# A change to a kernel

A Trainium2 kernel in raw Bass. Each change is traced through the code before it is run; then its result is given, and at the end why.

## The inputs

From the reference program:

~~~python
D_MODEL = 2048
BATCH = 1
SEQ = 256
DEPTH = 2
HEAD_DIM = 64
ATTN_WIDTH = D_MODEL // 2
N_Q_HEADS = ATTN_WIDTH // HEAD_DIM
N_KV_HEADS = N_Q_HEADS // 4
Q_PER_KV = N_Q_HEADS // N_KV_HEADS
KV_WIDTH = N_KV_HEADS * HEAD_DIM
WINDOW = 128
ATTN_BLOCK = 128
SSM_WIDTH = D_MODEL - ATTN_WIDTH
SSM_HEAD_DIM = 64
SSM_HEADS = SSM_WIDTH // SSM_HEAD_DIM
SSM_GROUPS = 4
HEADS_PER_GROUP = SSM_HEADS // SSM_GROUPS
D_STATE = 128
CONV_WIDTH = 4
CHUNK = 128
CONV_CH = SSM_WIDTH + 2 * SSM_GROUPS * D_STATE
MIX_WIDTH = ATTN_WIDTH + SSM_WIDTH
SPLIT_SIZES = (ATTN_WIDTH, KV_WIDTH, KV_WIDTH, SSM_WIDTH, CONV_CH, SSM_HEADS)
IN_PROJ_WIDTH = sum(SPLIT_SIZES)
SPLIT_POINTS = tuple(int(s) for s in np.cumsum(SPLIT_SIZES)[:-1])
D_FF = ((8 * D_MODEL // 3 + 255) // 256) * 256
EPS = 1e-6
DT_MIN = 0.001
DT_MAX = 0.1
kernel_name = 'hybrid_swa_sink_mamba2_parallel_heads'
_drawn_inputs = setup_inputs
def setup_inputs(seed: int = 0) -> dict:
    key = jax.random.key(seed)
    ks = jax.random.split(key, 20)
    f32 = jnp.float32
    def nrm(k, shape, scale):
        return jax.random.normal(k, shape, f32) * scale
    log_dt = jax.random.uniform(ks[9], (DEPTH, SSM_HEADS), f32,
                                float(np.log(DT_MIN)), float(np.log(DT_MAX)))
    dt0 = jnp.exp(log_dt)
    dt_bias = dt0 + jnp.log(-jnp.expm1(-dt0))
    return {
        'x': nrm(ks[0], (BATCH, SEQ, D_MODEL), 1.0),
        'attn_norm_w': 1.0 + nrm(ks[1], (DEPTH, D_MODEL), 0.02),
        'w_in': nrm(ks[2], (DEPTH, D_MODEL, IN_PROJ_WIDTH), D_MODEL ** -0.5),
        'q_norm_w': 1.0 + nrm(ks[3], (DEPTH, HEAD_DIM), 0.02),
        'k_norm_w': 1.0 + nrm(ks[4], (DEPTH, HEAD_DIM), 0.02),
        'sinks': nrm(ks[5], (DEPTH, N_Q_HEADS), 0.5),
        'conv_w': nrm(ks[6], (DEPTH, CONV_WIDTH, CONV_CH), CONV_WIDTH ** -0.5),
        'conv_b': nrm(ks[7], (DEPTH, CONV_CH), 0.02),
        'dt_bias': dt_bias,
        'a_log': jnp.log(jax.random.uniform(ks[8], (DEPTH, SSM_HEADS), f32, 1.0, 16.0)),
        'd_skip': 1.0 + nrm(ks[10], (DEPTH, SSM_HEADS), 0.1),
        'ssm_norm_w': 1.0 + nrm(ks[11], (DEPTH, SSM_WIDTH), 0.02),
        'w_out': nrm(ks[12], (DEPTH, MIX_WIDTH, D_MODEL), MIX_WIDTH ** -0.5),
        'ffn_norm_w': 1.0 + nrm(ks[13], (DEPTH, D_MODEL), 0.02),
        'w_gate': nrm(ks[14], (DEPTH, D_MODEL, D_FF), D_MODEL ** -0.5),
        'w_up': nrm(ks[15], (DEPTH, D_MODEL, D_FF), D_MODEL ** -0.5),
        'w_down': nrm(ks[16], (DEPTH, D_FF, D_MODEL), D_FF ** -0.5),
    }
def setup_inputs(seed=0):
    import zlib
    import numpy as np
    out = dict(_drawn_inputs(seed))
    spreads = {}
    factors = {'q_norm_w': 8.0,
     'k_norm_w': 8.0,
     'sinks': 87.978,
     'ssm_norm_w': 3.326,
     'ffn_norm_w': 3.181}
    for name, (base, spread) in spreads.items():
        noise = np.random.default_rng([zlib.crc32(name.encode()), seed]).standard_normal(out[name].shape)
        drawn = base * np.exp(spread * noise) if base else spread * noise
        out[name] = __import__('jax').numpy.asarray(drawn.astype(out[name].dtype))
    for name, factor in factors.items():
        out[name] = (out[name] * factor).astype(out[name].dtype)
    return out
~~~

## The kernel

This version passes the check below. Parts that the changes do not touch are left out, as marked.

~~~python
import math
from contextlib import ExitStack
import concourse.bass as bass
from concourse import mybir
ALU = mybir.AluOpType
ACT = mybir.ActivationFunctionType
F32 = mybir.dt.float32
F32R = mybir.dt.float32r
BF16 = mybir.dt.bfloat16
AX_X = mybir.AxisListType.X
P = 128
N = 512
HEAD = 64
Q_PER_KV = 4
CONV_W = 4
EPS = 1e-6
NEG = -1.0e30
RING = 4
WARM = 12
LEAD = 3
B_, C_ = 2, 3
def hybrid_decoder(nc, x, attn_norm_w, w_in, q_norm_w, k_norm_w, sinks, conv_w, conv_b, dt_bias, a_log,
                   d_skip, ssm_norm_w, w_out, ffn_norm_w, w_gate, w_up, w_down, out):
    DEPTH, D, _ = w_in.shape
    T = x.shape[1] // P
    TOK = T * P
    KT = D // P
    HQ = sinks.shape[1]
    HKV = HQ // Q_PER_KV
    HS = dt_bias.shape[1]
    GROUPS = 4
    HPG = HS // GROUPS
    GW = HPG * HEAD
    FF = w_gate.shape[2]
    FCH = FF // N
    DCH = D // N
    CT = N // P
    PPG = KT // 2
    assert T == 2 and KT == 16 and HQ == 16 and HS == 16 and FF == FCH * N and PPG % RING == 0
    KV_COL = HQ * HEAD
    Z_COL = KV_COL + 2 * HKV * HEAD
    XBC_COL = Z_COL + HS * HEAD
    DT_COL = XBC_COL + conv_b.shape[1]
    IN_COLS = [XBC_COL + N * j for j in range(4)] + [KV_COL, 0, N, Z_COL, Z_COL + N]
    G_IN = len(IN_COLS)
    OUT_ROWS = [0, 2, 4, 8, 10, 6, 12, 14]
    P_OUT = G_IN * PPG
    P_FF = P_OUT + DCH * PPG
    FT = FF // P
    PER_FF = 2 * PPG
    P_DOWN = P_FF + FCH * PER_FF
    DOWN = FT // 2
    PAIRS = P_DOWN + DCH * DOWN
    ALL = DEPTH * PAIRS
    GROUPS_ALL = G_IN + DCH + 2 * FCH + DCH
    def bank_of(layer, idx):
        return 2 * ((layer * GROUPS_ALL + idx) % 2)
    def in_bank(layer, g):
        return bank_of(layer, g)
    def out_bank(layer, n):
        return bank_of(layer, G_IN + n)
    def gate_bank(layer, c):
        return bank_of(layer, G_IN + DCH + 2 * c)
    def up_bank(layer, c):
        return bank_of(layer, G_IN + DCH + 2 * c + 1)
    def down_bank(layer, n):
        return bank_of(layer, G_IN + DCH + 2 * FCH + n)
    V_ATTN, V_FFN, V_SSM, V_CB, V_CW = 0, KT, 2 * KT, 2 * KT + 8, 2 * KT + 8 + 16
    V_Q = V_CW + CONV_W * 16
    V_K = V_Q + 1
    VROWS = V_K + 1
    SLOPES = [float(2.0 ** (-8.0 * (h + 1) / HQ)) for h in range(HQ)]
    ctx = ExitStack()
    with ctx:
        def sb(name, shape, dt=F32, align=32):
            return ctx.enter_context(nc.sbuf_tensor(name, shape, dt, align_bytes=align))
        def sem(name):
            return ctx.enter_context(nc.semaphore(name))
        ps = ctx.enter_context(nc.psum_tensor("ps", [P, 8, N], F32))
        raw = sb("raw", [P, RING, 2, N], F32, 512)
        w_hi = sb("w_hi", [P, RING, 2, N], F32R, 512)
        w_lo = sb("w_lo", [P, RING, 2, N], F32R, 512)
        xr = sb("xr", [P, T, D], F32, 512)
        ea = sb("ea", [P, HS])
        h_hi = sb("h_hi", [P, KT, TOK], F32R, 64)
        h_lo = sb("h_lo", [P, KT, TOK], F32R, 64)
        stage = sb("stage", [P, 2, T, N])
        ident = sb("ident", [P, P])
        identb = sb("identb", [P, P], BF16)
        tri = sb("tri", [P, P])
        ones = sb("ones", [P, P])
        maskb = sb("maskb", [P, HPG, P], BF16)
        dist = sb("dist", [P, 3 * P])
        MEANS = [D, HEAD, GW]
        numbers = sb("numbers", [P, 8])
        vrows = sb("vrows", [VROWS, P])
        vecs = sb("vecs", [P, VROWS])
        qw = sb("qw", [P, 1])
        dtb = sb("dtb", [P, HS])
        alog = sb("alog", [P, HS])
        dskip = sb("dskip", [P, HS])
        sink = sb("sink", [P, HQ])
        wdt = sb("wdt", [P, KT, HS])
        wdt_s = sb("wdt_s", [P, KT * 2 * HS + P - 2 * HS], F32R)
        wdt_parts = wdt_s[:, 0:KT * 2 * HS].rearrange("p (k a h) -> p k a h", a=2, h=HS)
        ssx = sb("ssx", [P, T, DCH])
        xsum = sb("xsum", [P, T])
        rsv = sb("rsv", [P, T])
        rs = sb("rs", [P, T])
        ssq = sb("ssq", [P, T, 8])
        rqv = sb("rqv", [P, T, 8])
        rq = sb("rq", [P, T, 8])
        ssg = sb("ssg", [P, 2, T, 2])
        rgv = sb("rgv", [P, T, 2])
        rg = sb("rg", [P, T, 2])
        rsb = sb("rsb", [P, TOK])
        dta_ = sb("dta", [P, T, HS])
        dt = sb("dt", [P, T, HS])
        cums = sb("cums", [P, 3, HS])
        ncum = sb("ncum", [P, T, HS])
        crest = sb("crest", [P, T, HS])
        PIECE = 32
        cpart = sb("cpart", [P, T, 4, PIECE], BF16)
        cumT = sb("cumT", [P, TOK], BF16)
        pick = sb("pick", [P, HS], BF16)
        togo = sb("togo", [P, HS])
        ecum = sb("ecum", [P, HS])
        dte = sb("dte", [P, HS])
        vaug = sb("vaug", [P, T, HKV, HEAD + 1])
        mx = sb("mx", [P, 4, 2, T])
        es = sb("es", [P, 2, 2, T])
        den = sb("den", [P, 2, 2, T])
        TILE = TOK * 4
        at_hi = (229344 - 2 * FT * TILE) // 1024 * 1024
        at_lo = at_hi + FT * TILE
        m_hi = f_hi = nc.alloc_sbuf_tensor_at("f_hi", [P, FT, TOK], F32R, offset=at_hi)
        m_lo = f_lo = nc.alloc_sbuf_tensor_at("f_lo", [P, FT, TOK], F32R, offset=at_lo)
        sp = nc.alloc_sbuf_tensor_at("sp", [P, 6, T, HS], F32, offset=at_lo + FT * TILE)
        dtx = nc.alloc_sbuf_tensor_at("dtx", [P, T, HS], F32, offset=at_lo + FT * TILE + 6 * T * HS * 4)
        free = {at_hi + KT * TILE: at_lo, at_lo + KT * TILE: at_lo + FT * TILE}
        def under(name, shape):
            size = 4 * math.prod(shape[1:])
            for at, end in free.items():
                if at + size <= end:
                    del free[at]
                    free[at + size] = end
                    return nc.alloc_sbuf_tensor_at(name, shape, F32, offset=at)
            raise ValueError(name)
        acc = under("acc", [P, CT, TOK])
        bt = under("bt", [P, GROUPS, TOK])
        ctm = under("ctm", [P, GROUPS, TOK])
        ys = under("ys", [P, T, HS * HEAD])
        kT = under("kT", [P, HKV, TOK])
        qT = under("qT", [P, HQ // 2, TOK])
        sc = under("sc", [P, 2, 2, 3 * P])
        decay = under("decay", [P, 2, HPG, P])
        pT = under("pT", [P, 2, 3 * P])
        btok = under("btok", [P, GROUPS, P])
        xdt = under("xdt", [P, 2, GW])
        dx = under("dx", [P, 2, GW])
        ao = under("ao", [P, 2, T, P])
        xde = under("xde", [P, GW])
        state = under("state", [P, GW])
        dtT = under("dtT", [P, TOK])
        raw_landed = [sem(f"raw_landed{i}") for i in range(RING)]
        hi_split = sem("hi_split")
        lo_split = sem("lo_split")
        pair_used = sem("pair_used")
        act_evac = sem("act_evac")
        mixed_added, down_added = sem("mixed_added"), sem("down_added")
        x_landed = [sem(f"x_landed{n}") for n in range(4)]
        rows_landed = sem("rows_landed")
        params_landed = sem("params_landed")
        set_up, ident_ready, const_ready = sem("set_up"), sem("ident_ready"), sem("const_ready")
        vec_psum, vec_ready = sem("vec_psum"), sem("vec_ready")
        xT_psum, h_hi_ready, h_lo_ready = sem("xT_psum"), sem("h_hi_ready"), sem("h_lo_ready")
        x_squares, x_sums, rs_ready = sem("x_squares"), sem("x_sums"), sem("rs_ready")
        wdt_hi_ready, wdt_lo_ready, dt_psum = sem("wdt_hi_ready"), sem("wdt_lo_ready"), sem("dt_psum")
        dtT_ready, dt_turned = sem("dtT_ready"), sem("dt_turned")
        cpart_ready, cumT_psum, cumT_ready = sem("cpart_ready"), sem("cumT_psum"), sem("cumT_ready")
# ... lines 181 to 199 left out
            def __init__(self, eng, s):
                self.eng, self.s, self.n = eng, s, 0
            def done(self, ins):
                self.n += 1
                ins.then_inc(self.s, 1)
                self.eng.wait_ge(self.s, self.n)
        def load_x(eng, n):
            cols = slice(n * N, (n + 1) * N)
            eng.dma_start(xr[:, :, cols], x[0, :, cols].rearrange("(t p) d -> p t d", p=P)).then_inc(x_landed[n], 16)
        block = ctx.enter_context(nc.Block())
        @block.sync
        def _(sp):
            load_x(sp, 0)
            def load_pair(slot, pair, source):
                sp.wait_ge(lo_split, pair + 1)
                sp.dma_start(raw[:, slot, :, :], source.rearrange("o (k p) n -> p (o k) n", p=P)) \
                    .then_inc(raw_landed[slot], 16)
            def load_rows(layer):
                one = slice(layer, layer + 1)
# ... lines 219 to 225 left out
                for at, src in ((V_Q, q_norm_w), (V_K, k_norm_w)):
                    sp.dma_start(vrows[at:at + 1, :].rearrange("o (w d) -> o w d", w=2),
                                 src[one, :].unsqueeze(1).broadcast_to([1, 2, HEAD])).then_inc(rows_landed, 16)
            def store(n):
                sp.wait_ge(down_added, (DEPTH - 1) * DCH + n + 1)
                sp.dma_start(out[0, :, n * N:(n + 1) * N].rearrange("(t p) d -> p t d", p=P),
                             xr[:, :, n * N:(n + 1) * N]).then_inc(stored, 16)
            def source(layer, p):
                one = slice(layer, layer + 1)
                if p < P_OUT:
                    w, r, col = w_in, 2 * (p % PPG), IN_COLS[p // PPG]
                elif p < P_FF:
                    w, r, col = w_out, OUT_ROWS[p % PPG], (p - P_OUT) // PPG * N
                elif p < P_DOWN:
                    c, q = (p - P_FF) // PER_FF, (p - P_FF) % PER_FF
                    w, r, col = (w_gate, w_up)[q // PPG], 2 * (q % PPG), c * N
                else:
                    n, q = (p - P_DOWN) // DOWN, (p - P_DOWN) % DOWN
                    w, r, col = w_down, 2 * q, n * N
                return w[one, r * P:(r + 2) * P, col:col + N]
            for layer in range(DEPTH):
                for p in range(PAIRS):
                    load_pair(p % RING, layer * PAIRS + p, source(layer, p))
                    if layer == 0 and p == 1:
                        load_rows(0)
                    if layer + 1 < DEPTH and p == P_DOWN - PER_FF:
                        load_rows(layer + 1)
                    if layer == DEPTH - 1 and p >= P_DOWN + DOWN and (p - P_DOWN) % DOWN == 8:
                        store((p - P_DOWN) // DOWN - 1)
            store(DCH - 1)
            sp.wait_ge(stored, DCH * 16)
        @block.gpsimd
        def _(pool):
            own = Steps(pool, pool_step)
            def once(ins, n=[0]):
                n[0] += 1
                ins.then_inc(set_up, 1)
                pool.wait_ge(set_up, n[0])
            for s, credit in ((lo_split, RING), (pair_used, RING)):
                pool.memset(numbers[:, 5:6], 0.0).then_inc(s, credit)
                once(pool.memset(numbers[:, 6:7], 0.0))
            once(pool.memset(ident[:, :], 0.0))
            once(pool.affine_select(out=ident[:, :], in_=ident[:, :], compare_op=ALU.not_equal, fill=1.0, base=0,
                                    pattern=[[-1, P]], channel_multiplier=1))
            pool.memset(numbers[:, 7:8], 0.0).then_inc(ident_ready, 1)
            once(pool.memset(ones[:, :], 1.0))
            once(pool.affine_select(out=tri[:, :], in_=ones[:, :], compare_op=ALU.is_ge, fill=0.0, base=0,
                                    pattern=[[1, P]], channel_multiplier=-1))
            once(pool.tensor_copy(identb[:, :], ident[:, :]))
            load_x(pool, 1)
            once(pool.memset(maskb[:, :, :], 0.0))
            once(pool.affine_select(out=maskb[:, :, :], in_=maskb[:, :, :], compare_op=ALU.is_ge, fill=NEG, base=0,
                                    pattern=[[0, HPG], [1, P]], channel_multiplier=-1))
            once(pool.iota(dist[:, 0:P], pattern=[[1, P]], base=0, channel_multiplier=-1,
                           allow_small_or_imprecise_dtypes=True))
            once(pool.iota(dist[:, P:3 * P], pattern=[[1, 2 * P]], base=-P, channel_multiplier=-1,
                           allow_small_or_imprecise_dtypes=True))
            once(pool.affine_select(out=dist[:, 0:P], in_=dist[:, 0:P], compare_op=ALU.is_ge, fill=NEG, base=0,
                                    pattern=[[-1, P]], channel_multiplier=1))
            once(pool.affine_select(out=dist[:, P:3 * P], in_=dist[:, P:3 * P], compare_op=ALU.is_ge, fill=NEG,
                                    base=P, pattern=[[-1, 2 * P]], channel_multiplier=1))
            once(pool.affine_select(out=dist[:, P:3 * P], in_=dist[:, P:3 * P], compare_op=ALU.is_gt, fill=NEG,
                                    base=0, pattern=[[1, 2 * P]], channel_multiplier=-1))
            for i, value in enumerate([1.0 / n for n in MEANS] + [EPS, -0.5]):
                once(pool.memset(numbers[:, i:i + 1], value))
            once(pool.memset(vaug[:, :, :, HEAD:HEAD + 1], 1.0))
            load_x(pool, 2)
            once(pool.memset(cpart[:, :, :, :], 0.0))
            once(pool.tensor_tensor(crest[:, 0, :], ident[:, 0:HS], ident[:, PIECE:PIECE + HS], ALU.add))
            once(pool.tensor_tensor(pick[:, :], crest[:, 0, :], ident[:, 2 * PIECE:2 * PIECE + HS], ALU.add))
            once(pool.memset(wdt_s[:, KT * 2 * HS:].bitcast(F32), 0.0))
            load_x(pool, 3)
            pool.memset(numbers[:, 7:8], 0.0).then_inc(const_ready, 1)
            for layer in range(DEPTH):
# ... lines 300 to 304 left out
                def power(out_, v, total, n, done):
                    def const(i):
                        c = numbers[:, i:i + 1]
                        return c.broadcast_to([P, v.shape[1]]) if len(v.shape) == 2 else \
                            c.unsqueeze(2).broadcast_to([P, v.shape[1], v.shape[2]])
                    own.done(pool.tensor_tensor(v, total, const(MEANS.index(n)), ALU.mult))
                    own.done(pool.tensor_tensor(v, v, const(3), ALU.add))
                    done(pool.tensor_tensor(out_, v, const(4), ALU.pow))
# ... lines 313 to 330 left out
                def scan_inputs(u):
# ... lines 332 to 334 left out
                    def spread(v):
                        return v.unsqueeze(2).broadcast_to([P, HPG, HEAD])
                    def heads(v):
                        return v.rearrange("p (h d) -> p h d", d=HEAD)
# ... lines 339 to 345 left out
                    x_in = heads(ys[:, c, cols])
                    pool.tensor_tensor(heads(xdt[:, b, :]), x_in, spread(dt[:, c, hs]), ALU.mult).then_inc(xdt_ready, 1)
                    if c == 0:
                        pool.tensor_tensor(heads(xde[:, :]), x_in, spread(dte[:, hs]), ALU.mult).then_inc(xdt_ready, 1)
# ... lines 350 to 376 left out
        def _(pe):
            def products(slot, pair, rows, bank, lhs_hi, lhs_lo, first, last):
                pe.wait_ge(lo_split, pair + (1 + RING))
                for k in range(2):
                    for lhs, w in ((lhs_hi, w_hi), (lhs_lo, w_hi), (lhs_hi, w_lo)):
                        for t in range(T):
                            done = nc.tensor.matmul(ps[:, bank + t, :], lhs[:, rows + k, t * P:(t + 1) * P],
                                                    w[:, slot, k, :],
                                                    start=(first and k == 0 and w is w_hi and lhs is lhs_hi),
                                                    stop=(last and k == 1 and w is w_lo))
                done.then_inc(pair_used, 1)
            def turned(bank, tiles, s, parts=1):
                for i, (at, src) in enumerate(tiles):
                    done = nc.tensor.transpose(ps[0:src.shape[1], bank + at // N, at % N:at % N + src.shape[0]],
                                               src, ident[0:src.shape[0], 0:src.shape[0]])
                    if (i + 1) % (len(tiles) // parts) == 0:
                        done.then_inc(s, 1)
            def chunk_tiles(v, n=CT):
                return [(m * TOK + t * P, v(t)[:, m * P:(m + 1) * P]) for m in range(n) for t in range(T)]
            def turn_x(layer, norm, n):
                if norm == 1:
                    pe.wait_ge(mixed_added, layer * DCH + (n + 1))
                elif layer == 0:
                    pe.wait_ge(x_landed[n], 16)
                else:
                    pe.wait_ge(down_added, (layer - 1) * DCH + (n + 1))
                if n >= 2:
                    pe.wait_ge(h_lo_ready, layer * 16 + (norm * 8 + 2 * (n - 1)))
                turned(4 + 2 * (n % 2), chunk_tiles(lambda t: xr[:, t, n * N:(n + 1) * N]), xT_psum, 2)
            def conv_in(layer, j):
                pe.wait_ge(act_evac, layer * G_IN + (j + 1))
                if j:
                    pe.wait_ge(tok_ready, layer * 3 + j)
                else:
                    pe.wait_ge(h_lo_ready, layer * 16 + 8)
                turned(4, chunk_tiles(lambda t: stage[:, j % 2, t, :]), ch_psum)
            def conv_out(layer, j):
                pe.wait_ge(silu_ready, layer * 4 + (j + 1))
                if j == B_:
                    tiles = [(g * P, bt[:, g, 0:P]) for g in range(GROUPS)]
                else:
                    tiles = [(t * N + m * P, acc[:, m, t * P:(t + 1) * P]) for t in range(T) for m in range(CT)]
                turned(4, tiles, tok_psum)
            def dt_products(layer):
                pe.wait_ge(wdt_lo_ready, layer + 1)
                for k in range(KT):
                    for h in (h_hi, h_lo):
                        done = nc.tensor.matmul(ps[:, 6, 0:TOK], wdt_s[:, k * 2 * HS:k * 2 * HS + P], h[:, k, :],
                                                start=(k == 0 and h is h_hi), stop=(k == KT - 1 and h is h_lo))
                done.then_inc(dt_psum, 1)
            def turn_dt(layer):
                pe.wait_ge(dtT_ready, layer + 1)
                turned(7, [(t * P, dtT[:, t * P:(t + 1) * P]) for t in range(T)], dt_turned)
            def cumulate(layer):
                pe.wait_ge(const_ready, 1)
                pe.wait_ge(dta_ready, layer * 2 + 2)
                for t in range(T):
                    nc.tensor.matmul(ps[:, 6, t * HS:(t + 1) * HS], tri[:, :], dta_[:, t, :], start=True, stop=True)
                nc.tensor.matmul(ps[:, 6, 2 * HS:3 * HS], ones[:, :], dta_[:, 0, :], start=True, stop=True) \
                    .then_inc(cum_psum, 1)
            def turn_cum(layer):
                pe.wait_ge(cpart_ready, layer + 1)
                for t in range(T):
                    last = nc.tensor.matmul(ps[:, 7, t * P:(t + 1) * P],
                                            cpart[:, t, :, :].rearrange("p a h -> p (a h)"), identb[:, :],
                                            start=True, stop=True)
                last.then_inc(cumT_psum, 1)
            def scan_a(layer, u):
                g, c = u // 2, u % 2
                if u == 0:
                    pe.wait_ge(silu_ready, layer * 4 + 4)
                    pe.wait_ge(cum_ready, layer + 1)
                    pe.wait_ge(cumT_ready, layer + 1)
                else:
                    pe.wait_ge(y_ready, layer * 8 + u)
                    pe.wait_ge(state_ready, layer * 4 + (u + 1) // 2)
                nc.tensor.matmul(ps[:, 6, :], identb[:, :], maskb[:, :, :].rearrange("p h l -> p (h l)"),
                                 start=True, stop=False, skip_group_check=True)
                for k in range(HPG):
                    h = g * HPG + k
                    nc.tensor.matmul(ps[:, 6, k * P:(k + 1) * P], pick[:, h:h + 1].broadcast_to([P, P]),
                                     cumT[:, c * P:(c + 1) * P], start=False, stop=(k == HPG - 1), skip_group_check=True)
                cols = slice(c * P, (c + 1) * P)
                nc.tensor.matmul(ps[:, 7, 0:P], bt[:, g, cols], ctm[:, g, cols], start=True, stop=True) \
                    .then_inc(seg_psum, 1)
            def scan_b(layer, u):
# ... lines 463 to 465 left out
                for k in range(HPG):
                    nc.tensor.matmul(ps[:, 7, 2 * P + k * HEAD:2 * P + (k + 1) * HEAD], decay[:, u % 2, k, :],
                                     xdt[:, u % 2, k * HEAD:(k + 1) * HEAD], start=True, stop=True)
                if c == 0:
                    if g == 0:
                        pe.wait_ge(tok_ready, layer * 3 + 3)
                    last = nc.tensor.matmul(ps[:, 6, 0:GW], btok[:, g, :], xde[:, :], start=True, stop=True)
                else:
                    pe.wait_ge(state_ready, layer * 4 + (g + 1))
# ... lines 475 to 504 left out
            def turn_p(layer, a):
                pe.wait_ge(p_ready, layer * 8 + (a + 1))
                if a == 1:
                    pe.wait_ge(qkT_ready, layer * 3 + 3)
                if a:
                    pe.wait_ge(pT_act, layer * 8 + a)
                    pe.wait_ge(pT_dve, layer * 8 + a)
                turned(4, [(half * N + i * P, sc[:, a % 2, half, i * P:(i + 1) * P])
                           for half in range(2) for i in range(3)], pT_psum)
            def weigh_v(layer, a):
# ... lines 515 to 522 left out
                for half in range(2):
                    o = [ps[:, 6, (half * T + t) * w:(half * T + t + 1) * w] for t in range(T)]
                    nc.tensor.matmul(o[0], pT[:, half, 0:P], vaug[:, 0, j, :], start=True, stop=True)
                    nc.tensor.matmul(o[1], pT[:, half, P:2 * P], vaug[:, 0, j, :], start=True, stop=False)
                    last = nc.tensor.matmul(o[1], pT[:, half, 2 * P:3 * P], vaug[:, 1, j, :], start=False, stop=True)
                last.then_inc(pv_psum, 1)
            def turn_ao(layer, a):
                pe.wait_ge(ao_ready, layer * 8 + (a + 1))
                if a >= 6:
                    pe.wait_ge(ma_lo, layer * 8 + a)
                turned(7, [(t * P, ao[:, a % 2, t, :]) for t in range(T)], aoT_psum)
            def turn_g(layer, z):
                pe.wait_ge(g_normed, layer * 4 + 2 * (z + 1))
                if z:
                    pe.wait_ge(mg_lo, layer * 4 + 2)
                turned(4, chunk_tiles(lambda t: ys[:, t, z * N:(z + 1) * N]), gT_psum, 2)
            def products_turned(slot, pair, rows, bank, first, last):
                pe.wait_ge(lo_split, pair + (1 + RING))
                for k in range(2):
                    for m in range(CT):
                        for h, w in ((h_hi, w_hi), (h_lo, w_hi), (h_hi, w_lo)):
                            done = nc.tensor.matmul(ps[:, bank + m // 2, m % 2 * TOK:(m % 2 + 1) * TOK],
                                                    w[:, slot, k, m * P:(m + 1) * P], h[:, rows + k, :],
                                                    start=(first and k == 0 and w is w_hi and h is h_hi and m % 2 == 0),
                                                    stop=(last and k == 1 and w is w_lo), skip_group_check=True)
                done.then_inc(pair_used, 1)
            def spread_rs(layer):
                pe.wait_ge(rs_ready, layer * 2 + 2)
                for t in range(T):
                    last = nc.tensor.transpose(ps[:, 6, t * P:(t + 1) * P], rs[:, t:t + 1].broadcast_to([P, P]),
                                               ident[:, :])
                last.then_inc(rsb_psum, 1)
            def turn_vecs(layer):
                pe.wait_ge(rows_landed, layer * 112 + 112)
                turned(6, [(0, vrows[:, :])], vec_psum)
            pe.wait_ge(ident_ready, 1)
            for _ in range(WARM):
                nc.tensor.matmul(ps[:, 5, 0:P], ident[:, :], ident[:, :], start=True, stop=True)
            for layer in range(DEPTH):
                base = layer * PAIRS
                if layer == 0:
                    turn_vecs(layer)
# ... lines 565 to 567 left out
                for g in range(G_IN):
# ... lines 569 to 574 left out
                    for q in range(PPG):
                        p = g * PPG + q
                        if g == 0:
                            pe.wait_ge(h_lo_ready, layer * 16 + (q + 1))
                        products(q % RING, base + p, 2 * q, in_bank(layer, g), h_hi, h_lo, q == 0, q == PPG - 1)
                        if layer == 0 and p in (0, 2):
                            turn_x(layer, 0, 2 + p // 2)
# ... lines 582 to 634 left out
                for c in range(FCH):
# ... lines 636 to 639 left out
                    for q in range(PPG):
                        if c == 0:
                            pe.wait_ge(h_lo_ready, layer * 16 + (8 + q + 1))
                        products_turned(q % RING, base + (P_FF + c * PER_FF + q), 2 * q, gate_bank(layer, c),
                                        q == 0, q == PPG - 1)
                        if c == 0 and q == 1:
# ... lines 646 to 650 left out
                    for q in range(PPG):
                        products_turned(q % RING, base + (P_FF + c * PER_FF + PPG + q), 2 * q, up_bank(layer, c),
                                        q == 0, q == PPG - 1)
                        if c == 0 and q == 0:
                            spread_rs(layer)
                for n in range(DCH):
# ... lines 657 to 662 left out
                    for q in range(DOWN):
                        if n == 0 and q % 2 == 0:
                            pe.wait_ge(ff_lo, layer * FCH + (q // 2 + 1))
                        products(q % RING if n % 2 == 0 else (q + 2) % RING, base + (P_DOWN + n * DOWN + q), 2 * q,
                                 down_bank(layer, n), f_hi, f_lo, q == 0, q == DOWN - 1)
                        if layer + 1 < DEPTH and n == 0 and q == 0:
                            turn_vecs(layer + 1)
                        if layer + 1 < DEPTH and n and q == 1:
                            if n == 2:
                                pe.wait_ge(vec_ready, layer + 2)
                            turn_x(layer + 1, 0, n - 1)
        @block.scalar
        def _(act):
            own = Steps(act, act_step)
            def split(pair):
                slot = pair % RING
                act.wait_ge(raw_landed[slot], 16 * (pair // RING + 1))
                act.wait_ge(pair_used, pair + 1)
                nc.scalar.copy(w_hi[:, slot, :, :], raw[:, slot, :, :]).then_inc(hi_split, 1)
            def turned_hi(dst, row, bank, vec, turned_, first, s):
                for b in range(2):
                    act.wait_ge(turned_, first + b)
                    for k in range(2):
                        m = 2 * b + k
                        last = nc.scalar.activation(dst[:, row + m, :], ps[:, bank + b, k * TOK:(k + 1) * TOK],
                                                    ACT.Copy, scale=vecs[:, vec + m:vec + m + 1])
                    last.then_inc(s, 1)
            def x_hi(layer, norm, n):
                turned_hi(h_hi, CT * n, 4 + 2 * (n % 2), (V_ATTN, V_FFN)[norm] + CT * n, xT_psum,
                          layer * 16 + (norm * 8 + 2 * n + 1), h_hi_ready)
            def squares(layer, out_, src, total, last=False):
                ins = nc.scalar.activation(out_, src, ACT.Square, accum_out=total)
                if last:
                    ins.then_inc(x_squares, 1)
                else:
                    own.done(ins)
            def x_square(layer, i):
                t, half = i // 2, i % 2
                for n in (2 * half, 2 * half + 1):
                    act.wait_ge(x_landed[n], 16)
                squares(layer, stage[:, 0].rearrange("p t n -> p (t n)"), xr[:, t, half * 2 * N:(half + 1) * 2 * N],
                        ssx[:, t, half:half + 1], i == 3)
            def x_chunk_squares(layer, norm, n):
                if norm:
                    act.wait_ge(mixed_added, layer * DCH + (n + 1))
                else:
                    act.wait_ge(down_added, (layer - 1) * DCH + (n + 1))
                for t in range(T):
                    squares(layer, stage[:, 0, t, :], xr[:, t, n * N:(n + 1) * N], ssx[:, t, n:n + 1],
                            n == DCH - 1 and t == T - 1)
            def evacuate(layer, g):
                act.wait_ge(pair_used, layer * PAIRS + ((g + 1) * PPG + RING))
                if g == 0:
                    act.wait_ge(rs_ready, layer * 2 + 1)
# ... lines 717 to 735 left out
            def silu(layer, j):
                act.wait_ge(conv_ready, layer * 4 + (j + 1))
                dst = bt if j == B_ else ctm if j == C_ else acc
                nc.scalar.activation(dst[:, :, :], acc[:, :, :], ACT.Silu).then_inc(silu_ready, 1)
            def to_tokens(layer, j):
                act.wait_ge(tok_psum, layer * 3 + (j + 1))
                if j == B_:
                    last = nc.scalar.copy(btok[:, :, :], ps[:, 4, :].rearrange("p (g s) -> p g s", g=GROUPS))
                else:
                    for t in range(T):
                        last = nc.scalar.copy(ys[:, t, j * N:(j + 1) * N], ps[:, 4 + t, :])
                last.then_inc(tok_ready, 1)
            def scale_qk(layer, k):
                act.wait_ge(qkT_psum, layer * 3 + (k + 1))
                for b in range(2):
                    dst = kT[:, 2 * b:2 * b + 2, :] if k == 0 else qT[:, 4 * (k - 1) + 2 * b:4 * (k - 1) + 2 * b + 2, :]
                    last = nc.scalar.activation(dst, ps[:, 4 + b, :].rearrange("p (a c) -> p a c", a=2), ACT.Copy,
                                                scale=vecs[:, V_K:V_K + 1] if k == 0 else qw[:, :])
                last.then_inc(qkT_ready, 1)
            def decays(layer, u):
                g, c = u // 2, u % 2
                act.wait_ge(seg_psum, layer * 8 + (u + 1))
                for k in range(HPG):
                    h = g * HPG + k
                    last = nc.scalar.activation(decay[:, u % 2, k, :], ps[:, 6, k * P:(k + 1) * P], ACT.Exp,
                                                bias=ncum[:, c, h:h + 1])
                last.then_inc(decay_ready, 1)
            def exps(layer, a):
                act.wait_ge(sc_ready, layer * 8 + (a + 1))
                for half in range(2):
                    for t in range(T):
                        v = sc[:, a % 2, half, t * P:(2 * t + 1) * P]
                        nc.scalar.activation(v, v, ACT.Exp, bias=mx[:, 2, half, t:t + 1])
                nc.scalar.activation(es[:, a % 2, :, :], mx[:, 3, :, :], ACT.Exp).then_inc(p_ready, 1)
            def p_out(layer, a):
                act.wait_ge(pT_psum, layer * 8 + (a + 1))
                nc.scalar.copy(pT[:, 0, :], ps[:, 4, 0:3 * P]).then_inc(pT_act, 1)
            def ao_hi(layer, a):
                act.wait_ge(aoT_psum, layer * 8 + (a + 1))
                nc.scalar.copy(m_hi[:, a, :], ps[:, 7, 0:TOK]).then_inc(ma_hi, 1)
            def gate_squares(layer, z):
                act.wait_ge(gated, layer * 2 + (z + 1))
                for t in range(T):
                    for g in range(2):
                        ins = nc.scalar.activation(stage[:, 1 - z, t, g * GW:(g + 1) * GW],
                                                   ys[:, t, z * N + g * GW:z * N + (g + 1) * GW], ACT.Square,
                                                   accum_out=ssg[:, z, t, g:g + 1])
                ins.then_inc(g_squares, 1)
            def g_hi(layer, z):
                turned_hi(m_hi, 8 + CT * z, 4, V_SSM + CT * z, gT_psum, layer * 4 + (2 * z + 1), mg_hi)
            def rsb_out(layer):
                act.wait_ge(rsb_psum, layer + 1)
                nc.scalar.copy(rsb[:, :], ps[:, 6, 0:TOK]).then_inc(rsb_ready, 1)
            def silu_gate(layer, c):
                act.wait_ge(gate_scaled, layer * FCH + c + 1)
                v = stage[:, 0].rearrange("p t n -> p (t n)")
                nc.scalar.activation(v, v, ACT.Silu).then_inc(gate_silu, 1)
            def ff_high(layer, c):
                act.wait_ge(ff_ready, layer * FCH + c + 1)
                nc.scalar.copy(f_hi[:, CT * c:CT * (c + 1), :],
                               stage[:, 1].rearrange("p t (a c) -> p (t a) c", a=2)).then_inc(ff_hi, 1)
# ... lines 797 to 806 left out
            for layer in range(DEPTH):
                base = layer * PAIRS
                for p in range(PAIRS):
# ... lines 810 to 818 left out
                    if p == 6:
                        act.wait_ge(params_landed, layer * 80 + 80)
                        nc.scalar.copy(wdt_parts[:, :, 0, :], wdt[:, :, :]).then_inc(wdt_hi_ready, 1)
                    if p % 8 == 7 and p < 63:
                        evacuate(layer, p // 8)
                    if p == 12:
                        act.wait_ge(dt_abs, layer + 1)
                        nc.scalar.activation(sp[:, 1, :, :], sp[:, 0, :, :], ACT.Exp, scale=-1.0)
                        nc.scalar.activation(ea[:, :], alog[:, :], ACT.Exp).then_inc(dt_exp, 1)
                    if p == 20:
                        act.wait_ge(cumT_psum, layer + 1)
                        nc.scalar.copy(cumT[:, :], ps[:, 7, 0:TOK]).then_inc(cumT_ready, 1)
                    if p == 19:
                        act.wait_ge(cum_ready, layer + 1)
# ... lines 833 to 840 left out
                    if 40 <= p < 56:
# ... lines 842 to 844 left out
                        elif u % 2 == 0:
                            act.wait_ge(y_psum, layer * 8 + (u + 1))
                            nc.scalar.copy(state[:, :], ps[:, 6, 0:GW]).then_inc(state_ready, 1)
                    if 57 <= p < 73 and p % 2:
                        exps(layer, (p - 57) // 2)
# ... lines 850 to 863 left out
                    if p in (82, 90, 98, 106):
                        x_chunk_squares(layer, 1, (p - 82) // 8)
                    if P_FF <= p < P_DOWN:
                        c, q = (p - P_FF) // PER_FF, (p - P_FF) % PER_FF
                        if c == 0 and q == PPG:
                            rsb_out(layer)
                        if q == (PPG + 2 if c == 0 else PPG):
                            silu_gate(layer, c)
                        if c and q == 0:
                            ff_high(layer, c - 1)
                    if p == P_DOWN:
                        ff_high(layer, FCH - 1)
                    if layer + 1 < DEPTH and p == P_DOWN + 1:
                        act.wait_ge(vec_psum, layer + 2)
                        own.done(nc.scalar.copy(vecs[:, :], ps[:, 6, 0:VROWS]))
                        nc.scalar.mul(qw[:, :], vecs[:, V_Q:V_Q + 1], HEAD ** -0.5).then_inc(vec_ready, 1)
                    if layer + 1 < DEPTH and p > P_DOWN + DOWN:
                        n, q = (p - P_DOWN) // DOWN - 1, (p - P_DOWN) % DOWN
                        if q == 1:
                            x_hi(layer + 1, 0, n)
                        if q == 2:
                            x_chunk_squares(layer + 1, 0, n)
        @block.vector
        def _(dve):
            own = Steps(dve, dve_step)
            v_ = nc.vector
            def split_lo(pair):
                slot = pair % RING
                dve.wait_ge(hi_split, pair + 1)
                v_.tensor_tensor(w_lo[:, slot, :, :], raw[:, slot, :, :], w_hi[:, slot, :, :].bitcast(F32),
                                 ALU.subtract).then_inc(lo_split, 1)
            def turned_lo(dst, hi, row, bank, vec, hi_ready, first, s):
                for b in range(2):
                    dve.wait_ge(hi_ready, first + b)
                    for k in range(2):
                        m = 2 * b + k
                        last = v_.scalar_tensor_tensor(dst[:, row + m, :], ps[:, bank + b, k * TOK:(k + 1) * TOK],
                                                       vecs[:, vec + m:vec + m + 1], hi[:, row + m, :].bitcast(F32),
                                                       ALU.mult, ALU.subtract)
                    last.then_inc(s, 1)
            def x_lo(layer, norm, n):
                turned_lo(h_lo, h_hi, CT * n, 4 + 2 * (n % 2), (V_ATTN, V_FFN)[norm] + CT * n, h_hi_ready,
                          layer * 16 + (norm * 8 + 2 * n + 1), h_lo_ready)
            def x_sum(layer, norm, n):
                dve.wait_ge(x_squares, layer * 2 + (norm + 1))
                v_.tensor_reduce(xsum[:, :], ssx[:, :, 0:n], AX_X, ALU.add).then_inc(x_sums, 1)
            def wdt_low(layer):
                dve.wait_ge(wdt_hi_ready, layer + 1)
                v_.tensor_tensor(wdt_parts[:, :, 1, :], wdt[:, :, :], wdt_parts[:, :, 0, :].bitcast(F32), ALU.subtract) \
                    .then_inc(wdt_lo_ready, 1)
            def dt_out(layer):
                dve.wait_ge(const_ready, 1)
                dve.wait_ge(dt_psum, layer + 1)
                v_.tensor_copy(dtT[:, :], ps[:, 6, 0:TOK]).then_inc(dtT_ready, 1)
            def dt_in(layer):
                dve.wait_ge(dt_turned, layer + 1)
# ... lines 920 to 947 left out
            def cum_out(layer):
                dve.wait_ge(cum_psum, layer + 1)
                own.done(v_.tensor_copy(cums[:, :, :], ps[:, 6, 0:3 * HS].rearrange("p (a h) -> p a h", a=3)))
                v_.tensor_scalar(ncum[:, :, :], cums[:, 0:2, :], -1.0, None, ALU.mult)
                v_.tensor_tensor(togo[:, :], cums[:, 2, :], cums[:, 0, :], ALU.subtract).then_inc(cum_ready, 1)
                own.done(v_.tensor_copy(cpart[:, :, 0, 0:HS], cums[:, 0:2, :]))
                own.done(v_.tensor_tensor(crest[:, :, :], cums[:, 0:2, :], cpart[:, :, 0, 0:HS], ALU.subtract))
                own.done(v_.tensor_copy(cpart[:, :, 1, 0:HS], crest[:, :, :]))
                v_.tensor_tensor(cpart[:, :, 2, 0:HS], crest[:, :, :], cpart[:, :, 1, 0:HS], ALU.subtract) \
                    .then_inc(cpart_ready, 1)
# ... lines 958 to 961 left out
                def tap(w):
                    at = V_CW + w * 16 + tile_
                    return vecs[:, at:at + 1]
# ... lines 965 to 973 left out
            def qk_sum(layer, k):
                dve.wait_ge(qk_squares, layer * 3 + (k + 1))
                if k:
                    dve.wait_ge(qk_scaled, layer * 3 + k)
                heads = HKV if k == 0 else 8
                for t in range(T):
                    last = v_.tensor_reduce(ssq[:, t, 0:heads], ps[:, in_bank(layer, 4 + k) + t, 0:heads * HEAD]
                                            .rearrange("p (h d) -> p h d", d=HEAD), AX_X, ALU.add)
                last.then_inc(qk_sums, 1)
            def mask_cb(layer, u):
                dve.wait_ge(decay_ready, layer * 8 + (u + 1))
                d = decay[:, u % 2, :, :]
                v_.tensor_tensor(d, d, ps[:, 7, 0:P].unsqueeze(1).broadcast_to([P, HPG, P]), ALU.mult) \
                    .then_inc(mt_ready, 1)
# ... lines 988 to 1015 left out
            def p_out(layer, a):
                dve.wait_ge(pT_psum, layer * 8 + (a + 1))
                v_.tensor_copy(pT[:, 1, :], ps[:, 5, 0:3 * P]).then_inc(pT_dve, 1)
# ... lines 1019 to 1028 left out
            def ao_lo(layer, a):
                dve.wait_ge(ma_hi, layer * 8 + (a + 1))
                v_.tensor_tensor(m_lo[:, a, :], ps[:, 7, 0:TOK], m_hi[:, a, :].bitcast(F32), ALU.subtract) \
                    .then_inc(ma_lo, 1)
            def g_lo(layer, z):
                turned_lo(m_lo, m_hi, 8 + CT * z, 4, V_SSM + CT * z, mg_hi, layer * 4 + (2 * z + 1), mg_lo)
            def add_mixed(layer, n):
                dve.wait_ge(pair_used, layer * PAIRS + (P_OUT + (n + 1) * PPG + RING))
                for t in range(T):
                    v = xr[:, t, n * N:(n + 1) * N]
                    last = v_.tensor_tensor(v, v, ps[:, out_bank(layer, n) + t, :], ALU.add)
                last.then_inc(mixed_added, 1)
            def add_down(layer, n):
                dve.wait_ge(pair_used, layer * PAIRS + (P_DOWN + (n + 1) * DOWN + RING))
                for t in range(T):
                    v = xr[:, t, n * N:(n + 1) * N]
                    last = v_.scalar_tensor_tensor(v, ps[:, down_bank(layer, n) + t, :], rs[:, t:t + 1], v,
                                                   ALU.mult, ALU.add)
                last.then_inc(down_added, 1)
            def by_tile(v):
                return v.rearrange("p b (a c) -> p (b a) c", a=2)
            def scale_gate(layer, c):
                if c == 0:
                    dve.wait_ge(rsb_ready, layer + 1)
                dve.wait_ge(pair_used, layer * PAIRS + (P_FF + c * PER_FF + PPG + RING))
                at = gate_bank(layer, c)
                v_.tensor_tensor(by_tile(stage[:, 0]), by_tile(ps[:, at:at + 2, :]),
                                 rsb[:, :].unsqueeze(1).broadcast_to([P, CT, TOK]), ALU.mult).then_inc(gate_scaled, 1)
            def form_ff(layer, c):
                dve.wait_ge(pair_used, layer * PAIRS + (P_FF + (c + 1) * PER_FF + RING))
                dve.wait_ge(gate_silu, layer * FCH + c + 1)
                at = up_bank(layer, c)
                v_.tensor_tensor(stage[:, 1], ps[:, at:at + 2, :], stage[:, 0], ALU.mult).then_inc(ff_ready, 1)
            def ff_low(layer, c):
                dve.wait_ge(ff_hi, layer * FCH + c + 1)
                tiles = slice(CT * c, CT * (c + 1))
                v_.tensor_tensor(f_lo[:, tiles, :], by_tile(stage[:, 1]), f_hi[:, tiles, :].bitcast(F32),
                                 ALU.subtract).then_inc(ff_lo, 1)
# ... lines 1067 to 1134 left out
_INS = ['x', 'attn_norm_w', 'w_in', 'q_norm_w', 'k_norm_w', 'sinks', 'conv_w', 'conv_b', 'dt_bias', 'a_log',
        'd_skip', 'ssm_norm_w', 'w_out', 'ffn_norm_w', 'w_gate', 'w_up', 'w_down']
def kernel(**inputs):
# ... lines 1138 to 1143 left out
    for name in _INS:
        a = _np.ascontiguousarray(inputs[name])
        arrays[f"in_{name}_dram"] = a
        args.append(nc.dram_tensor(f"in_{name}_dram", a.shape, _mybir.dt.from_np(a.dtype), kind="ExternalInput").ap())
    shape = inputs['x'].shape
    args.append(nc.dram_tensor("out_0_dram", shape, _mybir.dt.float32, kind="ExternalOutput").ap())
# ... lines 1150 to 1153 left out
~~~

## The check

Each version is built for the chip and then run in the instruction-level simulator with its race detector on. The run must end, and the outputs must be finite and agree with the reference within bounds. A version can fail by a data race, a semaphore race, a deadlock, NaN or inf, wrong values, a read of memory that it has not written, or a refusal by the build. The simulator fills memory that was never written with NaN and refuses most reads of bytes that still belong to an earlier tile. The race detector takes semaphore waits and drains, with what follows from them, as order. Queue order serves between TensorE's matmuls and transposes, except in the row-tile case below; on another engine it does not order a compute instruction's write after an earlier compute instruction's read, whatever the distance. It also counts as data races, when nothing orders them, two engines on one PSUM bank and 32-partition quadrant, reads included; two matmuls from different row tiles of one tiling mode into one bank and quadrant; and two Pool instructions in which different Q7 cores both read or both write the same 16 partitions, the cores being counted from each operand's start partition. A wait on an engine's compute instruction covers its earlier compute instructions. Most reads of SBUF or PSUM bytes last written under another tensor's name are refused, padding included.

## Change 1, to the kernel above

~~~diff
--- before.py
+++ after.py
@@ -53,6 +53,8 @@
     PAIRS = P_DOWN + DCH * DOWN
     ALL = DEPTH * PAIRS
     GROUPS_ALL = G_IN + DCH + 2 * FCH + DCH
+    def weights_stationary(p):
+        return P_FF <= p < P_DOWN
     def bank_of(layer, idx):
         return 2 * ((layer * GROUPS_ALL + idx) % 2)
     def in_bank(layer, g):
@@ -77,18 +79,25 @@
         def sem(name):
             return ctx.enter_context(nc.semaphore(name))
         ps = ctx.enter_context(nc.psum_tensor("ps", [P, 8, N], F32))
+        dta_ = nc.alloc_sbuf_tensor_at("dta", [P, T, HS], F32, offset=16512)
+        dt = nc.alloc_sbuf_tensor_at("dt", [P, T, HS], F32, offset=16512 + 128)
+        ncum = nc.alloc_sbuf_tensor_at("ncum", [P, T, HS], F32, offset=16512 + 256)
         raw = sb("raw", [P, RING, 2, N], F32, 512)
-        w_hi = sb("w_hi", [P, RING, 2, N], F32R, 512)
-        w_lo = sb("w_lo", [P, RING, 2, N], F32R, 512)
-        xr = sb("xr", [P, T, D], F32, 512)
-        ea = sb("ea", [P, HS])
-        h_hi = sb("h_hi", [P, KT, TOK], F32R, 64)
-        h_lo = sb("h_lo", [P, KT, TOK], F32R, 64)
+        w_hi_all = sb("w_hi", [P, RING, 2 * N + 32], F32R, 128)
+        w_lo_all = sb("w_lo", [P, RING, 2 * N + 32], F32R, 128)
+        def shifted(buffer, by):
+            return buffer[:, :, by:by + 2 * N].rearrange("p s (k n) -> p s k n", k=2)
+        w_hi, w_lo = shifted(w_hi_all, 0), shifted(w_lo_all, 0)
+        w_hi_s, w_lo_s = shifted(w_hi_all, 16), shifted(w_lo_all, 16)
+        def split_buffers(p):
+            return (w_hi_s, w_lo_s) if weights_stationary(p) else (w_hi, w_lo)
+        xr = sb("xr", [P, T, D], F32, 128)
+        h_hi = sb("h_hi", [P, KT, TOK], F32R, 128)
+        h_lo = sb("h_lo", [P, KT, TOK], F32R, 128)
         stage = sb("stage", [P, 2, T, N])
         ident = sb("ident", [P, P])
         identb = sb("identb", [P, P], BF16)
         tri = sb("tri", [P, P])
-        ones = sb("ones", [P, P])
         maskb = sb("maskb", [P, HPG, P], BF16)
         dist = sb("dist", [P, 3 * P])
         MEANS = [D, HEAD, GW]
@@ -114,14 +123,11 @@
         rgv = sb("rgv", [P, T, 2])
         rg = sb("rg", [P, T, 2])
         rsb = sb("rsb", [P, TOK])
-        dta_ = sb("dta", [P, T, HS])
-        dt = sb("dt", [P, T, HS])
+        ea = sb("ea", [P, HS])
         cums = sb("cums", [P, 3, HS])
-        ncum = sb("ncum", [P, T, HS])
         crest = sb("crest", [P, T, HS])
         PIECE = 32
         cpart = sb("cpart", [P, T, 4, PIECE], BF16)
-        cumT = sb("cumT", [P, TOK], BF16)
         pick = sb("pick", [P, HS], BF16)
         togo = sb("togo", [P, HS])
         ecum = sb("ecum", [P, HS])
@@ -138,10 +144,12 @@
         sp = nc.alloc_sbuf_tensor_at("sp", [P, 6, T, HS], F32, offset=at_lo + FT * TILE)
         dtx = nc.alloc_sbuf_tensor_at("dtx", [P, T, HS], F32, offset=at_lo + FT * TILE + 6 * T * HS * 4)
         free = {at_hi + KT * TILE: at_lo, at_lo + KT * TILE: at_lo + FT * TILE}
+        placed = {}
         def under(name, shape):
             size = 4 * math.prod(shape[1:])
             for at, end in free.items():
                 if at + size <= end:
+                    placed[name] = at
                     del free[at]
                     free[at + size] = end
                     return nc.alloc_sbuf_tensor_at(name, shape, F32, offset=at)
@@ -162,6 +170,7 @@
         xde = under("xde", [P, GW])
         state = under("state", [P, GW])
         dtT = under("dtT", [P, TOK])
+        cumT = nc.alloc_sbuf_tensor_at("cumT", [P, TOK], BF16, offset=placed["dtT"])
         raw_landed = [sem(f"raw_landed{i}") for i in range(RING)]
         hi_split = sem("hi_split")
         lo_split = sem("lo_split")
@@ -268,8 +277,8 @@
             once(pool.affine_select(out=ident[:, :], in_=ident[:, :], compare_op=ALU.not_equal, fill=1.0, base=0,
                                     pattern=[[-1, P]], channel_multiplier=1))
             pool.memset(numbers[:, 7:8], 0.0).then_inc(ident_ready, 1)
-            once(pool.memset(ones[:, :], 1.0))
-            once(pool.affine_select(out=tri[:, :], in_=ones[:, :], compare_op=ALU.is_ge, fill=0.0, base=0,
+            once(pool.memset(tri[:, :], 1.0))
+            once(pool.affine_select(out=tri[:, :], in_=tri[:, :], compare_op=ALU.is_ge, fill=0.0, base=0,
                                     pattern=[[1, P]], channel_multiplier=-1))
             once(pool.tensor_copy(identb[:, :], ident[:, :]))
             load_x(pool, 1)
@@ -432,7 +441,7 @@
                 pe.wait_ge(dta_ready, layer * 2 + 2)
                 for t in range(T):
                     nc.tensor.matmul(ps[:, 6, t * HS:(t + 1) * HS], tri[:, :], dta_[:, t, :], start=True, stop=True)
-                nc.tensor.matmul(ps[:, 6, 2 * HS:3 * HS], ones[:, :], dta_[:, 0, :], start=True, stop=True) \
+                nc.tensor.matmul(ps[:, 6, 2 * HS:3 * HS], tri[:, P - 1:P].broadcast_to([P, P]), dta_[:, 0, :], start=True, stop=True) \
                     .then_inc(cum_psum, 1)
             def turn_cum(layer):
                 pe.wait_ge(cpart_ready, layer + 1)
@@ -540,11 +549,11 @@
                 pe.wait_ge(lo_split, pair + (1 + RING))
                 for k in range(2):
                     for m in range(CT):
-                        for h, w in ((h_hi, w_hi), (h_lo, w_hi), (h_hi, w_lo)):
+                        for h, w in ((h_hi, w_hi_s), (h_lo, w_hi_s), (h_hi, w_lo_s)):
                             done = nc.tensor.matmul(ps[:, bank + m // 2, m % 2 * TOK:(m % 2 + 1) * TOK],
                                                     w[:, slot, k, m * P:(m + 1) * P], h[:, rows + k, :],
-                                                    start=(first and k == 0 and w is w_hi and h is h_hi and m % 2 == 0),
-                                                    stop=(last and k == 1 and w is w_lo), skip_group_check=True)
+                                                    start=(first and k == 0 and w is w_hi_s and h is h_hi and m % 2 == 0),
+                                                    stop=(last and k == 1 and w is w_lo_s), skip_group_check=True)
                 done.then_inc(pair_used, 1)
             def spread_rs(layer):
                 pe.wait_ge(rs_ready, layer * 2 + 2)
@@ -678,7 +687,7 @@
                 slot = pair % RING
                 act.wait_ge(raw_landed[slot], 16 * (pair // RING + 1))
                 act.wait_ge(pair_used, pair + 1)
-                nc.scalar.copy(w_hi[:, slot, :, :], raw[:, slot, :, :]).then_inc(hi_split, 1)
+                nc.scalar.copy(split_buffers(pair % PAIRS)[0][:, slot, :, :], raw[:, slot, :, :]).then_inc(hi_split, 1)
             def turned_hi(dst, row, bank, vec, turned_, first, s):
                 for b in range(2):
                     act.wait_ge(turned_, first + b)
@@ -890,7 +899,8 @@
             def split_lo(pair):
                 slot = pair % RING
                 dve.wait_ge(hi_split, pair + 1)
-                v_.tensor_tensor(w_lo[:, slot, :, :], raw[:, slot, :, :], w_hi[:, slot, :, :].bitcast(F32),
+                hi, lo = split_buffers(pair % PAIRS)
+                v_.tensor_tensor(lo[:, slot, :, :], raw[:, slot, :, :], hi[:, slot, :, :].bitcast(F32),
                                  ALU.subtract).then_inc(lo_split, 1)
             def turned_lo(dst, hi, row, bank, vec, hi_ready, first, s):
                 for b in range(2):
~~~

### Trace

1. The diff, in order.
 - `weights_stationary(p)`: true for P_FF <= p < P_DOWN.
 - `dta_`, `dt`, `ncum`: fixed at 16512, 16640, 16768, ahead of `raw`.
 - `w_hi`, `w_lo`: views into wider buffers with 2N+32 elements per slot, at shift 0, with twins `w_hi_s`, `w_lo_s` at shift 16. `split_buffers` picks a pair of views.
 - `xr`, `h_hi`, `h_lo`: alignment changes. `ea` moves, `ones` goes.
 - `placed` records `under` offsets; `cumT` is laid on `dtT`.
 - `tri` is built in place; `cumulate` uses a broadcast column of `tri` for `ones`.
 - `products_turned`, `split`, `split_lo` use the chosen views.

2. Constants. D_FF is 5716//256*256 = 5632, so FCH = 11 and FT = 44. P_OUT = 9*8 = 72, P_FF = 72+32 = 104, P_DOWN = 104+176 = 280, DOWN = 22, PAIRS = 280+88 = 368. 368 % 4 = 0, so slots agree across layers. `weights_stationary` reads names already bound above it.

3. Do the fixed tensors run into `raw`? Each is 2*16*4 = 128 bytes, so they fill 16512 to 16896, and 16896 = 33*512. `raw` is aligned to 512. If the stack's first free byte is above 16384 and at most 16896, `raw` starts at 16896 and the three sit exactly in the alignment gap. The printed lines do not give that first free byte. The Trainium skill gives a 16 KiB DMA scratch per partition; 16512 is that plus 128, and 384 bytes to the next 512 boundary is precisely three tensors. The layout fits a base of 16512, but the base itself is not shown, so a residue of doubt stays here.

4. Space, since the total is tight. at_hi = (229344-90112)//1024*1024 = 138240. With `raw` at 16896: raw ends 33280; w_hi is 4*1056*4 = 16896, ending 50176; w_lo 67072; xr 83456; h_hi 99840; h_lo 116224; stage 124416; ident 124928; identb 125184; tri 125696; maskb 126720; dist 128256; numbers 128288; vrows 128800; vecs (122 columns) 129288; qw starts 129312; dtb starts 129344; sink ends 129600; wdt 130624; wdt_s (608 elements) 133056; ssx 133088; xsum, rsv, rs lead to 133184; ssq, rqv, rq 133376; ssg 133408; rgv and rg lead to 133472; rsb 134496; ea 134560; cums 134752; crest 134880; cpart 135392; pick 135424; togo, ecum, dte 135616; vaug 137696; mx 137760; es 137792; den 137824. That is 416 bytes below at_hi. The old layout on the same base ends at 137824-1024+512+512+384 = 138208, also below. The upper regions end at 229248, unchanged.

5. Can the shifted views touch another slot? A slot is 1056 elements. Shift 0 covers 0..1023, shift 16 covers 16..1039. Both stay inside, and the two never spill into slot s+1. At the 2-D split, 1024 = 2*512, so `"p s (k n) -> p s k n"` is legal, and dim 0 remains the partition.

6. Does each reader get the view that was written? First trip, pair 0: p = 0, `split` writes `w_hi`, `split_lo` reads it and writes `w_lo`, `products` reads `w_hi`, `w_lo`. Pair 104 is slot 0: `split_buffers(104)` gives the shifted views, and the first `products_turned` has c = 0, q = 0, pair base+104, slot 0. Pair 279 is slot 3: c = 10, up q = 7, index 104+160+8+7 = 279, still shifted. Pair 280 returns to shift 0 and goes to `products`, n = 0, q = 0. Layer 1, pair 368+104 = 472: 472 % 368 = 104, shifted. The output group lines are partly left out, but `add_mixed` reads token-major banks, as `products` forms them.

7. Does the change of view open a race on a slot? Pair 104 overwrites bytes of pair 100. `act.wait_ge(pair_used, pair + 1)` with a credit of 4 needs 105, so 101 pairs, pair 100 included, are consumed. Pair 100's consumption followed `lo_split`, so its DVE reads and writes are ordered too. Pair 104's `w_lo_s` write waits for hi_split, 105, which follows that ACT wait. Both shifts are views of one tensor, and each read lies inside the latest full 1024-element write, so neither names nor unwritten padding matter.

8. Accumulation flags: `w is w_hi_s` compares the same objects that the tuple holds. Start is true for k = 0, h_hi and m = 0 or 2, once per bank; the m = 1 and 3 columns find clear bits and overwrite, as the Trainium skill's PSUM page states for a bank's first_mm. Unchanged in effect.

9. `tri` in place: memset under `once`, which waits `set_up`, then `affine_select` on identical partitions, also waited. Column 127 keeps 1 where 127 - p >= 0, so for every p. Broadcasting that column gives a 128x128 block of ones, hence the same chunk total. Is a stride-0 fp32 stationary operand legal? `rs[:, t:t+1].broadcast_to([P, P])` is already an fp32 transpose input and `pick` a broadcast stationary operand; the Trainium skill's weight-load column step range includes zero. `cumulate` waits `const_ready`, which follows the build of `tri`. No other printed use of `ones` is left.

10. `cumT` on `dtT`: 512 of 1024 bytes. `dtT` is written by `dt_out` and read by PE in `turn_dt`. Can ACT write `cumT` while PE still reads? ACT waits `cumT_psum` from `turn_cum`, which waits `cpart_ready`, from DVE after `cum_psum`, from `cumulate`, which needs `dta_ready`. The `dta_` values derive from the turned dt, whose reader waits `dt_turned`; `softplus` is partly left out, but that data chain forces `turn_dt` earlier. Closed for the first layer.

11. Next layer: `dt_out` rewrites `dtT` after `dt_psum` = layer+1. The last `cumT` read is `scan_a` u = 7 of the previous layer, earlier on PE than that layer's successor `dt_products`, and a wait on a PE instruction covers its earlier ones. Names: all 256 columns of `dtT` are rewritten before `turn_dt`, and all 256 of `cumT` before `scan_a`, which waits `cumT_ready`.

12. `cumT` also lies under f_hi. `ff_high` and `ff_low` come behind `pair_used` counts from gate and up groups, long after `scan_a` on PE. In the other direction, layer 1's `dt_psum` follows layer 0's down products, so f reads are finished. m_hi and m_lo use only the first KT tiles, and `under` starts at KT*TILE.

13. Weighing: no fault is found. The riskiest new access is `cumT` over `dtT`, closed by `act.wait_ge(cumT_psum, layer + 1)` one way and `dve.wait_ge(dt_psum, layer + 1)` the other. The remaining doubt is the stack's first byte in step 3; were it 16384, `raw` would cover the three small tensors. The forecast is a pass.

Verdict before the run: it passes the check (chance of passing: 85 in 100).

### Result

The version passed the check. It also gave the right result on a Trainium2 chip.

## Why change 1 passed

A near version failed with a data race:

~~~text
RaceCondition: Single-core race (core 0)
WRITE(w_hi_s_52) without proper synchronization with prior op READ(w_hi) which is DVE instruction #366, but this WRITE is only synchronized with DVE instructions through #361.
Prior Instruction I-20623 : DVE TensorTensor wait:S[hi_split]>=102 out=[dt.float32r@w_lo_set+1024:[[4096, 128], [1, 1024]]] in=[dt.float32@raw_set+1024:[[4096, 128], [1, 1024]], dt.float32@w_hi_set+1024:[[4096, 128], [1, 1024]]] op=AluOpType.subtract  update:S[lo_split]++1
Current Instruction I-17599 : ACT TensorCopy wait:S[pair_used]>=105 out=[dt.float32r@w_hi_s_52_set:[[4096, 128], [1, 1024]]] in=[dt.float32@raw_set:[[4096, 128], [1, 1024]]]  update:S[hi_split]++1
~~~

From that version to this one (the hunks that bear on the fault; 6 others are left out):

~~~diff
--- before.py
+++ after.py
@@ -84,10 +84,10 @@
         ncum = nc.alloc_sbuf_tensor_at("ncum", [P, T, HS], F32, offset=16512 + 256)
         raw = sb("raw", [P, RING, 2, N], F32, 512)
-        w_hi = sb("w_hi", [P, RING, 2, N], F32R, 512)
-        sb("w_gap", [P, 32])
-        w_lo = sb("w_lo", [P, RING, 2, N], F32R, 128)
-        sb("w_end", [P, 32])
-        w_hi_s = nc.alloc_sbuf_tensor_at("w_hi_s", [P, RING, 2, N], F32R, offset=33280 + 64)
-        w_lo_s = nc.alloc_sbuf_tensor_at("w_lo_s", [P, RING, 2, N], F32R, offset=33280 + RING * 2 * N * 4 + 128 + 64)
+        w_hi_all = sb("w_hi", [P, RING, 2 * N + 32], F32R, 128)
+        w_lo_all = sb("w_lo", [P, RING, 2 * N + 32], F32R, 128)
+        def shifted(buffer, by):
+            return buffer[:, :, by:by + 2 * N].rearrange("p s (k n) -> p s k n", k=2)
+        w_hi, w_lo = shifted(w_hi_all, 0), shifted(w_lo_all, 0)
+        w_hi_s, w_lo_s = shifted(w_hi_all, 16), shifted(w_lo_all, 16)
         def split_buffers(p):
             return (w_hi_s, w_lo_s) if weights_stationary(p) else (w_hi, w_lo)
~~~

Both shifts must keep slot s inside slot s. Here each slot is 1056 elements wide (`2 * N + 32`). `shifted(..., 0)` covers elements 0 to 1023 and `shifted(..., 16)` covers 16 to 1039, so a write to a slot meets only that slot's older pair. `act.wait_ge(pair_used, pair + 1)` covers that pair: for pair 104 it waits for 105, which with the credit of 4 means pairs 0 to 100 are consumed. Pair 100 was slot 0's last user.

The near version kept slots of 1024 elements and laid `w_hi_s` 64 bytes further on. `w_hi` starts at 33280, so its slot 1 starts at 37376, while slot 0 of `w_hi_s` covers 33344 to 37440. The last 64 bytes of the write fall in slot 1.

The message names that pair. The ACT write of `w_hi_s` slot 0 under `pair_used>=105` meets the DVE read of `w_hi+1024` under `hi_split>=102`, which is pair 101. Nothing in the wait reaches pair 101.

The deciding rule comes from the check and the message: a wait orders only what it covers. The near version's harm on a chip was not run. The passing version was right on one.

The trace in hindsight. The forecast was right. Steps 5 and 7 decided it: the slot bounds, then the count of 105 with its credit of 4. Step 4's byte sum recounts to 137824 against 138240.

No step that decides the result is false. Step 9's "weight-load column step range includes zero" leans on a Fast Weight Load condition, which excludes fp32, so it does not bear on the fp32 `tri`; the pass and the chip run settle that operand.

Step 3 rested on a guessed first free byte, and the pass settles that layout. Its range up to 16896 is too wide: with a first free byte above 16512 the three tensors would start below the alignment gap. Step 6 inferred the output groups and step 10 the dt chain past left-out lines.

To carry over. When a ring buffer gets a second view at a shifted start, check that each shifted slot ends before the next slot begins, because the reuse wait covers pairs only up to that slot's own previous one.
